# A change to a kernel

A Trainium2 kernel in raw Bass. Each change is traced through the code before it is run; then its result is given, and at the end why.

## The inputs

From the reference program:

~~~python
D_MODEL = 1024
BATCH = 1
SEQ = 256
DEPTH = 2
HEAD_DIM = 64
N_HEADS = D_MODEL // HEAD_DIM
SB_HEADS = N_HEADS // 4
DIL_HEADS = N_HEADS - SB_HEADS
DIL_PATTERNS = ((128, 1), (512, 4), (2048, 16))
DIL_GROUP_HEADS = DIL_HEADS // len(DIL_PATTERNS)
OUT_WIDTH = (SB_HEADS + DIL_GROUP_HEADS) * HEAD_DIM
BLOCK = 128
N_BUCKETS = 32
MAX_DISTANCE = 2048
D_FF = 2816
RWKV_HEAD = 64
RWKV_HEADS = D_MODEL // RWKV_HEAD
D_DECAY_LORA = 64
D_AAA_LORA = 64
D_GATE_LORA = 160
NORM_EPS = 1e-6
GN_EPS = 64e-5
NEG_INF = -1e30
N_EVEN = (DEPTH + 1) // 2
N_ODD = DEPTH // 2
D_PLE = 256
D_POOL = 512
D_CONV = D_MODEL - D_POOL
POOL_WINDOWS = (2, 4, 8, 16)
N_POOL_GROUPS = len(POOL_WINDOWS)
POOL_GROUP_DIM = D_POOL // N_POOL_GROUPS
CONV_WIDTH = 31
D_IN_PROJ = D_POOL + 2 * D_CONV
D_FF_DENSE = 2816
N_EXPERTS = 8
TOP_K = 2
D_FF_EXPERT = 3584
N_DENSE = (DEPTH + 1) // 2
N_MOE = DEPTH // 2
DEEPNORM_ALPHA = (2.0 * DEPTH) ** 0.25
DEEPNORM_BETA = (8.0 * DEPTH) ** -0.25
def setup_inputs(seed=0):
    out = dict(first_inputs(seed))
    for name, value in second_inputs(seed + 1).items():
        if name != "x":
            out[name + "_2"] = value
    return out
def setup_inputs(seed=0):
    import zlib
    import numpy as np
    out = dict(_drawn_inputs(seed))
    spreads = {}
    factors = {'attn_q_norm': 7.901,
     'attn_k_norm': 7.716,
     'rw_w1': 8.0,
     'rw_w2': 8.0,
     'rw_a2': 2.903,
     'rw_kk': 80.579,
     'rw_lnx_b': 8.0,
     'pool_scale_2': 23.347,
     'conv_b_2': 6.582,
     'conv_ln_g_2': 27.573,
     'conv_ln_b_2': 29.994}
    for name, (base, spread) in spreads.items():
        noise = np.random.default_rng([zlib.crc32(name.encode()), seed]).standard_normal(out[name].shape)
        drawn = base * np.exp(spread * noise) if base else spread * noise
        out[name] = __import__('jax').numpy.asarray(drawn.astype(out[name].dtype))
    for name, factor in factors.items():
        out[name] = (out[name] * factor).astype(out[name].dtype)
    return out
~~~

## The kernel

This version passes the check below. Parts that the changes do not touch are left out, as marked.

~~~python
from contextlib import ExitStack
import numpy as np
import concourse.bass as bass
from concourse import mybir
F32 = mybir.dt.float32
F32R = mybir.dt.float32r
ALU = mybir.AluOpType
ACT = mybir.ActivationFunctionType
AX_X = mybir.AxisListType.X
P = 128
D = 1024
T = 256
KT = D // P
TT = T // P
D_FF = 2816
D_FF_EXPERT = 3584
N_EXPERTS = 8
CHUNK = 256
# ... lines 19 to 42 left out
HALVES = 4
# ... lines 44 to 86 left out
    before = (row < col).astype(np.float32)
# ... lines 88 to 115 left out
def stream_order():
    order = []
    def several(name, first, n, split=True):
        order.extend((name, i, split) for i in range(first, first + n))
    def ffn(gate, up, down, first, n, before_last=None):
        for i in range(n + 1):
            if i < n:
                order.extend([(gate, first + i, True), (up, first + i, True)])
            if i == n and before_last is not None:
# ... lines 125 to 128 left out
    ffn("ffn_w_gate", "ffn_w_up", "ffn_w_down", 0, n_ffn)
    several("attn_w_in", 0, 12)
    several("attn_w_out", 0, 2)
    ffn("ffn_w_gate", "ffn_w_up", "ffn_w_down", n_ffn, n_ffn)
    ffn("ffn_w_gate", "ffn_w_up", "ffn_w_down", 2 * n_ffn, n_ffn)
# ... lines 134 to 140 left out
    ffn("ffn_w_gate", "ffn_w_up", "ffn_w_down", 3 * n_ffn, n_ffn)
    for layer in range(2):
# ... lines 143 to 148 left out
        if layer == 0:
            ffn("dense_w1_2", "dense_w3_2", "dense_w2_2", 0, n_ffn, ("ple_w_2", 0, True))
# ... lines 151 to 187 left out
class Kernel:
    def __init__(self, nc, ctx, dram, out):
# ... lines 190 to 203 left out
        self.w_hi, self.w_hi_scratch = sb_rounded("weights_hi", HALVES * HALF)
        self.w_lo, self.w_lo_scratch = sb_rounded("weights_lo", HALVES * HALF)
# ... lines 206 to 229 left out
        self.bank = [ctx.enter_context(nc.psum_tensor(f"bank{i}", [P, 512], F32)) for i in range(8)]
# ... lines 231 to 243 left out
        self.src_hi, self.src = track("source_hi_ready"), track("source_ready")
        self.all_src_hi, self.all_src = track("all_source_hi_ready"), track("all_source_ready")
        self.x_added, self.x_normed = track("x_added"), track("x_normed")
        self.norm_sums, self.norm_roots, self.normed = track("norm_sums"), track("norm_roots"), track("normed")
        self.ffn, self.all = FfnTracks(track, "ffn"), FfnTracks(track, "all")
# ... lines 249 to 273 left out
        self.half = {(*stream[n][:2], s): j for j, (n, s) in enumerate(self.halves)}
# ... lines 275 to 280 left out
        first = min(n for n, (name, _, _) in enumerate(self.stream) if name.startswith("exp_"))
        self.first_wide = first
        turn = [RAW_SLOTS + i for i in range(MORE_SLOTS)] + [(first - len(AFTER_MIXES) + i) % RAW_SLOTS for i in range(RAW_SLOTS)]
        self.slot, self.landing, self.before = [], [], []
# ... lines 285 to 314 left out
    def weights(self, j):
        at = slice((j % HALVES) * HALF, (j % HALVES + 1) * HALF)
        return self.w_hi[:, at], self.w_lo[:, at]
    def taken(self, name, i, part=1):
        return self.w_read, self.half[name, i, part] + 1
# ... lines 320 to 324 left out
def ahead(k, name, i, part, done, most=HALVES):
    n = k.unit[name, i]
    if part is None:
        before = [j for j, (m, _) in enumerate(k.halves) if m < n]
        upto = len(before) + HALVES
    else:
        upto = k.half[name, i, part] + most
# ... lines 332 to 334 left out
def split_hi(k, name, i, part=None, most=HALVES):
    for j in ahead(k, name, i, part, k.hi_done, most):
# ... lines 337 to 340 left out
        if j >= HALVES:
            k.act.wait_ge(k.w_read, j - HALVES + 1)
        k.act.copy(k.weights(j)[0], raw_half(k, j)).then_inc(k.w_hi_ready, 1)
        k.hi_done = j + 1
def split_lo(k, name, i, part=None, most=HALVES):
    for j in ahead(k, name, i, part, k.lo_done, most):
        hi, lo = k.weights(j)
        k.dve.wait_ge(k.w_hi_ready, j + 1)
        k.dve.tensor_tensor(lo, raw_half(k, j), hi.bitcast(F32), ALU.subtract).then_inc(k.w_ready, 1)
        k.lo_done = j + 1
def split_both(split, k, name, i):
    split(k, name, i, 0)
    split(k, name, i, 1)
def mm(k, dst, lhsT, rhs, start, stop, shared=False):
    return k.pe.matmul(dst, lhsT, rhs, start=start, stop=stop, skip_group_check=shared)
def mm3(k, dst, w, at, src, src_at, start, stop, shared, moving_weights=False):
    for i, (a, b) in enumerate(((0, 0), (0, 1), (1, 0))):
        lhsT, rhs = (src[b][:, src_at], w[a][:, at]) if moving_weights else (w[a][:, at], src[b][:, src_at])
        ins = mm(k, dst, lhsT, rhs, start and i == 0, stop and i == 2, shared)
    return ins
def source_hi(k, fill, i, piece, width=T, src_hi=None):
    src_hi = src_hi or k.src_hi
    k.act.copy(blk(k.source[0], i, width), piece).then_inc(*src_hi.step((fill, i)))
def source_lo(k, fill, i, piece, width=T, src_hi=None, src=None):
    src_hi, src = src_hi or k.src_hi, src or k.src
    k.dve.wait_ge(*src_hi.at((fill, i)))
    k.dve.tensor_tensor(blk(k.source[1], i, width), piece, blk(k.source[0], i, width).bitcast(F32),
                        ALU.subtract).then_inc(*src.step((fill, i)))
# ... lines 369 to 379 left out
def root_scalar(k, f, bank, n, eps):
    k.act.wait_ge(*k.norm_sums.at((f, "square")))
    k.act.activation(k.std[:, :], k.bank[bank][:, 0:T], ACT.Sqrt, bias=k.con(eps),
                     scale=1.0 / n).then_inc(*k.norm_roots.step((f, "std")))
# ... lines 384 to 438 left out
def token_norm_vector(k, f, z, centred, ready, by_halves=False):
# ... lines 440 to 447 left out
    def scale(q):
# ... lines 449 to 459 left out
    if by_halves:
# ... lines 461 to 464 left out
        scale(0)
        scale(2)
        spread(0)
        spread(1)
        scale(1)
        scale(3)
# ... lines 471 to 476 left out
    scale(0)
    stats(3)
    moments(1)
    scale(2)
    spread(1)
    scale(1)
    scale(3)
def token_norm_scalar(k, f, tt):
    n = TokenNorm(k)
    k.act.wait_ge(*k.normed.at((f, "moments", tt)))
    k.act.activation(n.std[tt], n.var[tt], ACT.Sqrt, bias=k.con("eps_ln"), scale=1.0)\
# ... lines 488 to 502 left out
def token_turned_scalar(k, f, banks, bias, high, step):
    for kt in range(KT):
        k.act.wait_ge(*k.norm_sums.at((f, "turned", kt // 2)))
        k.act.activation(high(kt), turned(k, banks, kt), ACT.Identity, bias=k.col(bias, f[1] * KT + kt),
                         scale=1.0).then_inc(*step(kt))
def turned_low_vector(k, fill, f, banks, bias, high, low, kt):
    k.dve.wait_ge(*k.src_hi.at((fill, kt | 1)))
    k.dve.scalar_tensor_tensor(low(kt), turned(k, banks, kt), k.col(bias, f[1] * KT + kt), high(kt).bitcast(F32),
                               ALU.add, ALU.subtract).then_inc(*k.src.step((fill, kt)))
def norm_to_x_vector(k, f, centred, order=(0, 1, 2, 3)):
    n = TokenNorm(k)
    _, bias = norm_rows(k, f)
    for q in order:
        tt, c = divmod(q, 2)
        k.dve.wait_ge(*k.normed.at((f, "centred", q)))
        k.dve.scalar_tensor_tensor(quarter(k.x, q), quarter(centred, q), n.rstd[tt], quarter(bias, c), ALU.mult, ALU.add)\
            .then_inc(*k.x_normed.step((f, q)))
def add_x_tensor(k, start):
    for q in range(4):
        mm(k, k.bank[q][:, :], k.con("alpha_ident"), quarter(k.x, q), start, False, True)
def split_x_scalar(k, fill, x_ready, f, src_hi=None):
# ... lines 524 to 531 stand in the diff
        ready(kt)
        mm(k, bank[:, :], w[0][:, at], k.source_pairs[:, 2 * kt * T:2 * (kt + 1) * T], kt == 0, False, True)
    k.pe.wait_ge(k.w_ready, j + 1)
    for kt, at in tiles:
        ins = mm(k, bank[:, 0:T], w[1][:, at], ffn_source(k, 0, kt), False, kt == KT - 1, True)
    return ins
def unit_banks(k, i):
    return [[k.bank[(4 if i else 0) + 2 * b + part] for part in range(2)] for b in range(2)]
def ffn_tensor(k, f, tr, names, first, n, late=False):
    gate_name, up_name, down_name = names
    for i in range(n):
        banks = unit_banks(k, i)
        for part, name in ((0, gate_name), (1, up_name)):
            for s in range(2):
                j = k.half[name, first + i, s]
                k.pe.wait_ge(k.w_hi_ready, j + 1)
                for b in range(2):
# ... lines 549 to 554 left out
                    ins = both_parts(k, banks[b][part], k.weights(j), j, tiles,
                                     lambda kt: k.pe.wait_ge(*k.src.at((f, kt))) if awaited else None)
# ... lines 557 to 563 left out
        if i > 0 and late:
            down_tensor(k, f, tr, down_name, first, i - 1, n)
        elif i > 0:
            down_tokens_tensor(k, f, tr, down_name, first, i - 1, n, True)
    if late:
        down_tensor(k, f, tr, down_name, first, n - 1, n)
    else:
        k.pe.wait_ge(*tr.hidden.at((f, n - 1, 1, "bank")))
        per_layer_input_tensor(k, 0)
        last_down_tokens_tensor(k, f, tr, down_name, first + n - 1, n - 1)
def down_tokens_tensor(k, f, tr, name, first, i, n, with_x=False):
    for b in range(2):
        j = k.half[name, first + i, b]
# ... lines 577 to 589 left out
def last_down_tokens_tensor(k, f, tr, name, u, i, taken=2):
    halves = [k.half[name, u, b] for b in range(2)]
    k.pe.wait_ge(k.w_ready, halves[1] + 1)
    k.pe.wait_ge(*tr.hidden.at((f, i, 1, "lo")))
    for q in range(4):
# ... lines 595 to 599 left out
        if q < 3 or not taken:
            ins.then_inc(*tr.down.step((f, q)))
    if taken:
        ins.then_inc(k.w_read, taken)
def down_tensor(k, f, tr, name, first, i, n):
    for b in range(2):
        j = k.half[name, first + i, b]
# ... lines 607 to 617 left out
def ffn_scalar(k, f, tr, names, first, n, late=False):
    gate_name, up_name, down_name = names
# ... lines 620 to 625 left out
        bank = unit_banks(k, i)[b][part]
        k.act.copy(blk(tile, 2 * (i % 2) + b), bank[:, T:2 * T]).then_inc(*tr.gates.step((f, i, b, ("gate", "up")[part])))
    for i in range(n):
        first_late = late and i == 0
        split_both(split_hi, k, gate_name, first + i)
        split_hi(k, up_name, first + i, 0)
        k.act.wait_ge(*k.taken(gate_name, first + i))
# ... lines 633 to 637 left out
        for b in range(2):
            k.act.wait_ge(*(tr.products.at((f, i)) if b == 0 else k.taken(up_name, first + i)))
# ... lines 640 to 643 left out
        for b in range(2):
            j = 2 * (i % 2) + b
            k.act.wait_ge(*tr.hidden.at((f, i, b, "product")))
            if i >= 2:
                k.act.wait_ge(*k.taken(down_name, first + i - 2))
            k.act.copy(blk(k.hidden[0], j), blk(k.act_buf, j)).then_inc(*tr.gates.step((f, i, b, "hi")))
        if i > 0:
            split_both(split_hi, k, down_name, first + i - 1)
    if late:
        split_both(split_hi, k, down_name, first + n - 1)
    else:
        split_hi(k, "ple_w_2", 0, 0)
        split_hi(k, down_name, first + n - 1, 0)
def ffn_vector(k, f, tr, names, first, n, late=False):
    gate_name, up_name, down_name = names
# ... lines 659 to 667 left out
    for i in range(n):
        split_both(split_lo, k, gate_name, first + i)
        split_lo(k, up_name, first + i, 0)
# ... lines 671 to 675 left out
        split_lo(k, up_name, first + i, 1)
# ... lines 677 to 686 left out
            j = 2 * (i % 2) + b
            piece = blk(k.act_buf, j)
            k.dve.wait_ge(*tr.gates.at((f, i, b, "silu")))
            k.dve.wait_ge(*tr.hidden.at((f, i, b, "up" if late else "bank")))
            k.dve.tensor_tensor(piece, piece, blk(k.xn, j), ALU.mult).then_inc(*tr.hidden.step((f, i, b, "product")))
        for b in range(2):
            j = 2 * (i % 2) + b
            k.dve.wait_ge(*tr.gates.at((f, i, b, "hi")))
            k.dve.tensor_tensor(blk(k.hidden[1], j), blk(k.act_buf, j), blk(k.hidden[0], j).bitcast(F32), ALU.subtract)\
                .then_inc(*tr.hidden.step((f, i, b, "lo")))
# ... lines 697 to 714 stand in the diff
DENSE_NAMES = ("dense_w1_2", "dense_w3_2", "dense_w2_2")
EXPERT_IN, EXPERT_DOWN = "exp_in_2", "exp_w2_2"
FFN_UNITS = D_FF // CHUNK
EXPERT_UNITS = D_FF_EXPERT // CHUNK
def half_ffn_tensor(k, which):
    ffn_tensor(k, f"half{which}", k.ffn, FFN_NAMES, which * FFN_UNITS, FFN_UNITS, True)
def half_ffn_scalar(k, which, before):
    f = f"half{which}"
    for i in range(KT):
        if before is not None:
# ... lines 725 to 728 left out
        elif i == 2:
            split_hi(k, "ffn_w_gate", 0, 0, 1)
        elif i == KT // 2:
            k.act.wait_ge(k.x_landed[1], 16)
        k.act.activation(ffn_source(k, 0, i), blk(k.x, i), ACT.Copy,
                         scale=k.col("ffn_norm", which * KT + i)).then_inc(*k.src_hi.step((f, i)))
    if which == 0:
        for most in (2, 3):
            split_hi(k, "ffn_w_gate", 0, 0, most)
    squares_scalar(k, f, k.x, KT, lambda i: None)
# ... lines 739 to 747 stand in the diff
        k.dve.scalar_tensor_tensor(ffn_source(k, 1, i), blk(k.x, i), k.col("ffn_norm", which * KT + i),
# ... lines 749 to 755 stand in the diff
    n = KT // 2
    k.pool.wait_ge(*k.norm_roots.at((f, "square", KT - 1)))
    while n > 0:
        k.pool.tensor_tensor(k.sq[:, 0:n * T], k.sq[:, 0:n * T], k.sq[:, n * T:2 * n * T], ALU.add)\
            .then_inc(*k.square_sum.step((f, n)))
        k.pool.wait_ge(*k.square_sum.at((f, n)))
        n //= 2
def project_tensor(k, name, i, bank, fill=None, tokens_first=False, between=None, blocks=1):
    for s in range(2):
        jh = k.half[name, i, s]
        k.pe.wait_ge(k.w_ready, jh + 1)
        for j in range(2):
            for k4 in range(KT // 2):
                kt = s * KT // 2 + k4
                if fill is not None and j == 0:
                    k.pe.wait_ge(*k.src.at((fill, kt // blocks)))
# ... lines 772 to 778 left out
        if s == 0 and between is not None:
# ... lines 780 to 862 left out
def attention_out_tensor(k, u, s, blocks):
    j = k.half["attn_w_out", u, s]
    k.pe.wait_ge(k.w_ready, j + 1)
    k.pe.wait_ge(*k.src.at(("merged", MERGED_AT + 2 * u + s)))
    at = slice((MERGED_AT + 2 * u + s) * T, (MERGED_AT + 2 * u + s + 1) * T)
    for c in blocks:
# ... lines 869 to 872 left out
    if KT - 1 in blocks:
        ins.then_inc(k.w_read, 1)
def token_sums_tensor(k):
    bank = k.bank[SUMS_BANK]
# ... lines 877 to 882 left out
    rows, block, bank = slice(HEAD * (h % 2), HEAD * (h % 2) + HEAD), h // 2, k.bank[h]
# ... lines 884 to 890 left out
    bank, plus, between = k.bank[h], a.slot[h][:, N_LOGIT:2 * N_LOGIT], a.slot[h][:, 2 * N_LOGIT:3 * N_LOGIT]
# ... lines 892 to 898 left out
    rows, bank, wt = slice(HEAD * (h % 2), HEAD * (h % 2) + HEAD), k.bank[h], a.slot[h][:, 3 * N_LOGIT:4 * N_LOGIT]
# ... lines 900 to 945 left out
def attention_scalar(k):
    a = AttentionTiles(k)
    for i in range(KT):
        k.act.wait_ge(*k.x_added.at(("half0", i)))
        k.act.activation(blk(k.source[0], i), blk(k.x, i), ACT.Copy, scale=k.col("mix_norm", i))\
            .then_inc(*k.src_hi.step(("attn", i)))
    squares_scalar(k, "attn", k.x, KT, lambda i: None)
    k.act.mul(a.minus, k.con("ident"), -1.0).then_inc(*k.at_act.step("minus"))
    for i in range(12):
        split_hi(k, "attn_w_in", i, 0)
        if i == 3:
            for h in range(SB_HEADS):
                soft = a.slot[h][:, 0:N_LOGIT]
                k.act.wait_ge(*k.at_act.at(("exp", h)))
                k.act.activation(soft, soft, ACT.Ln, bias=k.con("one"), scale=1.0).then_inc(*k.at_act.step(("ln", h)))
# ... lines 961 to 963 left out
        if i == 1:
            root_scalar(k, "attn", SUMS_BANK, D, "eps_rms")
            k.act.activation(a.std_of_token, k.bank[SUMS_BANK][:, T:T + TT], ACT.Sqrt, bias=k.con("eps_rms"), scale=1.0 / D)\
                .then_inc(*k.norm_roots.step(("attn", "std_of_token")))
        bank = k.bank[unit_bank(i)]
        if i in BY_TOKENS:
            k.act.wait_ge(*k.taken("attn_w_in", i))
# ... lines 971 to 973 left out
            for tt in range(TT):
                ins = k.act.activation(a.V[:, tt * D + block * T:tt * D + (block + 1) * T], bank[:, tt * T:(tt + 1) * T],
                                       ACT.Copy, scale=a.rstd_of_token[:, tt:tt + 1])
            ins.then_inc(*k.at_act.step(("unit", i)))
        elif i >= 2:
            k.act.wait_ge(*k.taken("attn_w_in", i))
# ... lines 980 to 983 left out
        if i == 2:
# ... lines 985 to 988 left out
            for h in range(SB_HEADS):
                soft = a.slot[h][:, 0:N_LOGIT]
                k.act.wait_ge(*k.at_act.at(("abs", h)))
                k.act.activation(soft, soft, ACT.Exp, scale=-1.0).then_inc(*k.at_act.step(("exp", h)))
# ... lines 993 to 997 left out
        for u in NORM_AFTER.get(i, ()):
# ... lines 999 to 1001 left out
            k.act.activation(a.norm_tiles(u)[0], k.bank[6 + u % 2][:, :], ACT.Sqrt, scale=1.0 / HEAD)\
# ... lines 1003 to 1025 left out
    for u in range(2):
        split_both(split_hi, k, "attn_w_out", u)
def dilated_exp_scalar(k, a, j):
    for tt in (1, 0):
        width, w4 = N_GROUPS * P * (tt + 1), a.task(j, tt)
        small = w4[:, 2 * N_GROUPS * T:2 * N_GROUPS * T + 4]
        k.act.wait_ge(*k.at_dve.at(("least", j, tt)))
        k.act.activation(w4[:, 0:width], w4[:, 0:width], ACT.Exp, bias=small[:, 1:2], scale=1.0,
                         accum_out=small[:, 2:3]).then_inc(*k.at_act.step(("exp", j, tt)))
def dilated_turn_scalar(k, a, j):
    for tt in (1, 0):
        n, pt = N_GROUPS * (tt + 1), a.task(j, tt)[:, N_GROUPS * T:2 * N_GROUPS * T]
        for p0 in range(0, n, 4):
            m = min(4, n - p0)
            k.act.wait_ge(*k.at_mm.at(("turned", j, tt, p0 // 4)))
            k.act.copy(pt[:, p0 * P:(p0 + m) * P], task_banks(k, j, tt)[p0 // 4][:, 0:m * P])\
                .then_inc(*k.at_act.step(("turned", j, tt, p0 // 4)))
# ... lines 1043 to 1048 stand in the diff
            .then_inc(*k.src.step(("attn", i)))
    for i in range(12):
        split_lo(k, "attn_w_in", i, 0)
        if i == 3:
            k.dve.wait_ge(k.tables_landed, 48)
            for h in range(SB_HEADS):
                soft, plus, between = (a.slot[h][:, n * N_LOGIT:(n + 1) * N_LOGIT] for n in range(3))
                k.dve.wait_ge(*k.at_act.at(("ln", h)))
                k.dve.scalar_tensor_tensor(plus, k.bank[h][:, 0:N_LOGIT], 0.0, soft, ALU.max, ALU.add)\
                    .then_inc(*k.at_dve.step(("plus", h)))
            for h in range(SB_HEADS):
# ... lines 1060 to 1071 left out
        split_lo(k, "attn_w_in", i, 1)
# ... lines 1073 to 1090 left out
                                       ALU.mult).then_inc(*k.at_dve.step(("normed", u)))
    dilated_share_vector(k, a, 0)
    dilated_logits_vector(k, a, 1)
    for i in range(2):
        source_lo(k, "merged", MERGED_AT + i, blk(a.merged, i))
    dilated_share_vector(k, a, 1)
    dilated_logits_vector(k, a, 2)
    dilated_share_vector(k, a, 2)
    dilated_logits_vector(k, a, 3)
    source_lo(k, "merged", MERGED_AT + 2, blk(a.merged, 2))
    dilated_share_vector(k, a, 3)
# ... lines 1102 to 1110 stand in the diff
        k.dve.scalar_tensor_tensor(blk(k.x, c), k.bank[OUT_BANKS[c // 2]][:, (c % 2) * T:(c % 2 + 1) * T], 1.0, blk(k.x, c),
                                   ALU.mult, ALU.add).then_inc(*k.x_added.step(("attn", c)))
def dilated_logits_vector(k, a, j):
    for tt in (1, 0):
        n_keys = P * (tt + 1)
        width, per_bank = N_GROUPS * n_keys, min(N_GROUPS, 512 // n_keys)
        w4 = a.task(j, tt)
        small = w4[:, 2 * N_GROUPS * T:2 * N_GROUPS * T + 4]
        off = (j * N_GROUPS * N_LOGIT) + (0 if tt == 0 else N_GROUPS * P)
        k.dve.wait_ge(*k.at_mm.at(("logits", j, tt)))
# ... lines 1121 to 1197 left out
        earlier = RW_USES[n - 4]
# ... lines 1199 to 1211 left out
def rwkv_project_tensor(k, t, use, name, u, which):
    w = k.raw_unit(name, u)
    k.pe.wait_ge(*k.landed(k.unit[name, u]))
    bank = claim_bank(k, (use, u))
    for j in range(2):
        for kt in range(KT):
            if j == 0 and u == 0:
                k.pe.wait_ge(*k.rw_dve.at((which, kt)))
            ins = mm(k, bank[:, j * T:(j + 1) * T], w[:, kt * CHUNK + j * P:kt * CHUNK + (j + 1) * P],
                     blk(t.xm[which], kt), kt == 0, kt == KT - 1)
# ... lines 1222 to 1226 left out
    bank = claim_bank(k, ("norm", u))
# ... lines 1228 to 1232 left out
    bank = claim_bank(k, ("inv", u))
# ... lines 1234 to 1238 left out
    bank = claim_bank(k, ("bonus", u))
# ... lines 1240 to 1243 left out
    bank = claim_bank(k, ("turn", u))
# ... lines 1245 to 1255 left out
        bank = claim_bank(k, ("gate", c // 2))
# ... lines 1257 to 1263 left out
def wo_tensor(k, t, u, blocks):
    w = k.raw_unit("rw_wo", u)
    if 0 in blocks:
        k.pe.wait_ge(*k.landed(k.unit["rw_wo", u]))
        claim_bank(k, ("wo", u))
    for kt in blocks:
# ... lines 1270 to 1300 left out
def rwkv_tensor(k):
# ... lines 1302 to 1306 left out
    for i, which in enumerate((MIX_W, MIX_A)):
        for kt in range(KT):
            k.pe.wait_ge(*k.rw_dve.at((which, kt)))
            ins = mm(k, use_bank(k, ("lora", i))[0:HEAD, 0:T], w_in[:, (i * KT + kt) * HEAD:(i * KT + kt + 1) * HEAD],
                     blk(t.xm[which], kt), kt == 0, kt == KT - 1)
# ... lines 1312 to 1343 left out
    for blocks in (range(KT - 2 * PAIRS, KT - PAIRS), range(KT - PAIRS, KT)):
        for v in range(4):
            for _ in wo_tensor(k, t, v, blocks):
# ... lines 1347 to 1370 left out
def rwkv_scalar(k):
# ... lines 1372 to 1380 left out
    for i, (dst, offset) in enumerate(((t.ld, "rw_w0"), (t.a, "rw_a0"))):
        for c in range(0, KT, 2):
            n = 4 * i + c // 2
            k.act.wait_ge(*(k.raw_taken.at(("lora_out", 0)) if n == 7 else k.rw_mm.at(("out", n))))
            for j in range(2):
                ins = k.act.activation(blk(dst, c + j), use_bank(k, ("out", n))[:, j * T:(j + 1) * T], ACT.Sigmoid,
                                       bias=k.col(offset, c + j), scale=1.0)
# ... lines 1388 to 1393 left out
    for u in range(UNITS):
        k.act.wait_ge(*ve.at(("before", u)))
        k.act.activation(unit_of(t.grow, u), unit_of(t.cum, u), ACT.Exp, scale=DECAY_SCALE)
        k.act.activation(unit_of(t.ld, u), unit_of(t.ld, u), ACT.Exp, scale=DECAY_SCALE)
        k.act.activation(unit_of(t.cum, u), unit_of(t.cum, u), ACT.Exp, scale=-DECAY_SCALE)\
# ... lines 1399 to 1482 left out
def rwkv_vector(k):
# ... lines 1484 to 1492 left out
    def mixed(which):
        for kt in range(KT):
            dve.scalar_tensor_tensor(blk(t.xm[which], kt), blk(t.xx, kt), k.col("rw_mix", which * KT + kt),
                                     blk(k.xn, kt), ALU.mult, ALU.add).then_inc(*k.rw_dve.step((which, kt)))
# ... lines 1497 to 1528 left out
    split_lo(k, "rw_wo", 3)
# ... lines 1530 to 1548 left out
N_MAT = 2 * TT
C = RW_CHUNK
QUADRANTS = ((0, 0), (1, 1), (0, 1), (1, 0))
def half_columns(z, size, which):
    return z.rearrange("p (q w b) -> p q w b", w=2, b=size)[:, :, which, :]
# ... lines 1554 to 1559 left out
        first, second = t.homes[slot]
# ... lines 1561 to 1571 left out
        self.S = [t.states[:, (slot * 4 + i) * HEAD:(slot * 4 + i + 1) * HEAD] for i in range(4)]
# ... lines 1573 to 1585 left out
def pair_tensor(k, t, kt, slot):
# ... lines 1587 to 1593 left out
    for s in range(TT):
        for i, src in enumerate((z.bt, z.kt_)):
            for h, c in QUADRANTS:
                at = (2 * s + i) * P
                mm(k, z.b[h][part(c), at:at + P].rearrange("p (w t) -> p w t", w=2), src[part(h), chunk_columns(s, c)],
# ... lines 1599 to 1613 left out
    for li, size in enumerate(LEVELS):
# ... lines 1615 to 1629 left out
        elif 1 < li < 4:
            dst, src = (("BH", z.bt), ("KH", z.kt_))[li - 2]
            pe.wait_ge(*g.at((kt, dst)))
            for s in range(TT):
                ins = pe.transpose(b1[:, s * P:(s + 1) * P], src[:, s * P:(s + 1) * P], ident)
# ... lines 1635 to 1696 left out
def pair_scalar(k, t, kt, slot):
# ... lines 1698 to 1732 left out
    act.activation(z.y2, b0[:, 0:T], ACT.Sqrt, bias=k.con("eps_gn"), scale=1.0 / HEAD).then_inc(*a.step((kt, "std")))
    yield
def pair_vector(k, t, kt, slot):
# ... lines 1736 to 1741 left out
    for h in range(2):
        half = 2 * N_MAT * C
        dve.wait_ge(*p.at((kt, "sc", 1, 1, h, 1 - h)))
        dve.tensor_tensor(z.sc_cols[:, h * half:(h + 1) * half].rearrange("p (m x) -> p m x", m=N_MAT),
# ... lines 1746 to 1757 left out
    earlier = finish_vector(k, t, kt - PAIRS, slot) if kt >= PAIRS else None
    for li, size in enumerate(LEVELS):
        last = li == len(LEVELS) - 1
        if earlier is not None:
# ... lines 1762 to 1821 left out
def pair_gpsimd(k, t, kt, slot):
# ... lines 1823 to 1826 left out
    def hat(src, name):
        src3 = src.rearrange("p (c t) -> p c t", t=C)
# ... lines 1829 to 1885 left out
def mixer_tensor(k, layer):
    t = MixerTiles(k)
    f = ("conv", layer)
    for q, u in enumerate(IN_ORDER):
        if q >= 4:
            k.pe.wait_ge(*k.mix_act.at((layer, "in", q - 4)))
        project_tensor(k, "w_in_2", 6 * layer + u, 4 + q % 4, ("mix", layer) if q == 0 else None, blocks=1 + layer)
# ... lines 1893 to 1919 left out
    for half in range(2):
        j = k.half["conv_pw_2", layer, half]
        k.pe.wait_ge(k.w_ready, j + 1)
        for c in range(4):
            for k2 in range(2):
                kt = 2 * half + k2
                if c == 0:
                    k.pe.wait_ge(*k.src.at((f, kt)))
# ... lines 1928 to 1933 left out
    halves = [k.half["w_out_2", 4 * layer + 3, s] for s in range(2)]
# ... lines 1935 to 1944 left out
def mixer_out_tensor(k, layer, v, s, fill):
    j, kt = k.half["w_out_2", 4 * layer + v, s], 2 * v + s
    k.pe.wait_ge(k.w_ready, j + 1)
    k.pe.wait_ge(*k.src.at((fill, 3 if v < 2 else 1)))
# ... lines 1949 to 1954 left out
def mixer_scalar(k, layer):
# ... lines 1956 to 1959 left out
    if layer == 0:
        split_x_scalar(k, ("mix", 0), k.x_added, "half3")
        norm_rows_load(k, ("ln2", 0))
    norm_rows_load(k, ("ln1", layer))
    for q, u in enumerate(IN_ORDER):
        split_both(split_hi, k, "w_in_2", 6 * layer + u)
        bank, two = k.bank[4 + q % 4], slice(2 * (u % 2) * T, 2 * (u % 2) * T + 2 * T)
        k.act.wait_ge(*k.taken("w_in_2", 6 * layer + u))
# ... lines 1968 to 1976 left out
    for g in range(4):
        k.act.wait_ge(*(k.mix_mm.at((layer, "pool", g)) if g < 3 else k.raw_taken.at(("pool_w_2", layer))))
        k.act.activation(blk(k.source[0], g), k.bank[g][:, 0:T], ACT.Copy, scale=k.col("pool_scale_2", layer * 4 + g))\
            .then_inc(*k.src_hi.step((("pool", layer), g)))
# ... lines 1981 to 1988 left out
    for g in range(4):
        k.act.wait_ge(*k.mix_dve.at((layer, "scaled", g)))
        k.act.activation(blk(t.y, g), blk(t.y, g), ACT.Silu, bias=k.col("conv_ln_b_2", layer * 4 + g), scale=1.0)\
            .then_inc(*k.mix_act.step((layer, "silu", g)))
        k.act.wait_ge(*k.mix_act.at((layer, "silu", g)))
        k.act.copy(blk(k.source[0], 4 + g), blk(t.y, g)).then_inc(*k.src_hi.step((f, g)))
    split_hi(k, "w_out_2", 4 * layer + 1, 1)
    split_both(split_hi, k, "conv_pw_2", layer)
    k.act.wait_ge(*k.taken("conv_pw_2", layer))
    for u in range(2):
        k.act.copy(blk(k.source[0], 2 + u, 2 * T), k.bank[6 + u][:, :]).then_inc(*k.src_hi.step((("point", layer), u)))
    split_both(split_hi, k, "w_out_2", 4 * layer + 2)
    k.act.wait_ge(k.p_landed, 16 * (layer + 1))
    k.act.copy(k.p_parts[0], p_tile(k)).then_inc(*k.src_hi.step(("p", layer)))
# ... lines 2003 to 2008 left out
    if layer == 0:
        token_turned_scalar(k, f, LN1_BANKS, "ln1_b_2", lambda i: ffn_source(k, 0, i), lambda i: k.src_hi.step(("dense", i)))
# ... lines 2011 to 2022 left out
                    k.dve.wait_ge(*k.mix_dve.at((layer, "v", g)))
                    ins = k.dve.tensor_scalar(y, tap, w, k.col("conv_b_2", layer * 4 + g), ALU.mult, ALU.add)
                else:
                    k.dve.wait_ge(*k.mix_dve.at((layer, "tap", g, j - 1)))
                    ins = k.dve.scalar_tensor_tensor(y, tap, w, y, ALU.mult, ALU.add)
                ins.then_inc(*k.mix_dve.step((layer, "tap", g, j)))
                yield
def some(steps, n):
    for _ in range(n):
        next(steps, None)
# ... lines 2033 to 2039 stand in the diff
        split_lo(k, "w_in_2", 6 * layer + u, 0)
        some(taps, 8 if q > 3 else 0)
        split_lo(k, "w_in_2", 6 * layer + u, 1)
        some(taps, 8 if q == 4 else 0)
        if u >= 4:
            k.dve.wait_ge(*k.mix_act.at((layer, "in", q)))
            for g in (2 * (u - 4), 2 * (u - 4) + 1):
                k.dve.tensor_tensor(t.vp[:, g, PAD_CONV:VP], blk(t.val, g), blk(t.gate, g), ALU.mult)\
                    .then_inc(*k.mix_dve.step((layer, "v", g)))
    some(taps, 2 * (CONV_WIDTH - TE_TAPS) - 24)
    split_lo(k, "pool_w_2", layer)
    for g in range(4):
        k.dve.wait_ge(*k.src_hi.at((("pool", layer), g)))
        k.dve.scalar_tensor_tensor(blk(k.source[1], g), k.bank[g][:, 0:T], k.col("pool_scale_2", layer * 4 + g),
                                   blk(k.source[0], g).bitcast(F32), ALU.mult, ALU.subtract)\
            .then_inc(*k.src.step((("pool", layer), g)))
    some(taps, 2 * (CONV_WIDTH - TE_TAPS))
    split_lo(k, "w_out_2", 4 * layer, 0)
# ... lines 2058 to 2065 left out
    split_lo(k, "w_out_2", 4 * layer, 1)
# ... lines 2067 to 2070 left out
    split_lo(k, "w_out_2", 4 * layer + 1, 0)
    for g in range(4):
        k.dve.wait_ge(*k.src_hi.at((f, g)))
        k.dve.tensor_tensor(blk(k.source[1], 4 + g), blk(t.y, g), blk(k.source[0], 4 + g).bitcast(F32), ALU.subtract)\
            .then_inc(*k.src.step((f, g)))
    split_lo(k, "w_out_2", 4 * layer + 1, 1)
    split_both(split_lo, k, "conv_pw_2", layer)
    for u in range(2):
        source_lo_wide(k, ("point", layer), u, 2 + u, k.bank[6 + u][:, :])
    split_both(split_lo, k, "w_out_2", 4 * layer + 2)
    k.dve.wait_ge(*k.src_hi.at(("p", layer)))
    k.dve.tensor_tensor(k.p_parts[1], p_tile(k), k.p_parts[0].bitcast(F32), ALU.subtract).then_inc(*k.src.step(("p", layer)))
    split_lo(k, "w_out_2", 4 * layer + 3, 0)
    f = ("ln1", layer)
    token_norm_vector(k, f, lambda q: k.bank[q][:, :], t.z,
                      lambda q: k.dve.wait_ge(*(k.mix_mm.at((layer, "out", q)) if q < 3 else k.taken("w_out_2", 4 * layer + 3))))
# ... lines 2087 to 2091 left out
def source_lo_wide(k, fill, i, at, piece):
    k.dve.wait_ge(*k.src_hi.at((fill, i)))
    k.dve.tensor_tensor(blk(k.source[1], at, 2 * T), piece, blk(k.source[0], at, 2 * T).bitcast(F32), ALU.subtract)\
        .then_inc(*k.src.step((fill, i)))
def mixer_gpsimd(k, layer):
    t = MixerTiles(k)
    if layer == 0:
        k.pool.wait_ge(*k.x_added.at(("rwkv", KT - 1)))
        k.pool.wait_ge(k.w_ready, k.half["ffn_w_up", 3 * FFN_UNITS, 1] + 1)
# ... lines 2101 to 2131 left out
def per_layer_input_tensor(k, layer, taken=1):
    for s in range(2):
        j = k.half["ple_w_2", layer, s]
        k.pe.wait_ge(k.w_ready, j + 1)
        k.pe.wait_ge(*k.src.at(("p", layer)))
# ... lines 2137 to 2141 left out
        if taken == 1 or s == 1:
            ins.then_inc(k.w_read, taken)
def gate_products_tensor(k, layer, u, s, tt):
    c, j, ins = u // 2, k.half["ple_gate_w_2", 4 * layer + u, s], None
# ... lines 2146 to 2151 left out
def per_layer_tensor(k, layer):
    f = ("ln2", layer)
    token_norm_tensor(k, f, (dense_z, moe_z)[layer](k), gate_turn_banks(layer))
    for u in range(3):
        for s in range(2):
            k.pe.wait_ge(k.w_ready, k.half["ple_gate_w_2", 4 * layer + u, s] + 1)
            if u < 2:
                k.pe.wait_ge(*k.src.at((f, 3 if u == 0 else 5 + 2 * s)))
# ... lines 2160 to 2162 left out
    k.pe.wait_ge(k.w_ready, k.half["ple_gate_w_2", 4 * layer + 3, 1] + 1)
# ... lines 2164 to 2183 left out
def per_layer_scalar(k, layer):
# ... lines 2185 to 2189 left out
    token_turned_scalar(k, f, banks, "ln2_b_2", lambda i: blk(k.source[0], i), lambda i: k.src_hi.step((f, i)))
    for u in range(4):
        if u < 3:
            split_both(split_hi, k, "ple_gate_w_2", 4 * layer + u)
        else:
            split_hi(k, "ple_gate_w_2", 4 * layer + u, 0)
        if u % 2:
            for tt in range(TT):
                q = 2 * tt + u // 2
                k.act.wait_ge(*(k.ple_mm.at(layer) if u == 3 and tt == 0 else k.taken("ple_gate_w_2", 4 * layer + u)))
                k.act.activation(quarter(gate, q), k.bank[GATE_BANKS[layer][q]][:, :], ACT.Sigmoid)\
                    .then_inc(*k.ple_act.step((layer, q)))
    if layer == 0:
        for pair in range(KT // 2):
            k.act.wait_ge(*k.mix_mm.at(("x", pair)))
            k.act.copy(blk(k.source[0], pair, 2 * T), k.bank[banks[pair]][:, :]).then_inc(*k.src_hi.step((("mix", 1), pair)))
def per_layer_vector(k, layer):
    gate, prod = per_layer_tiles(k)
    f, z, banks = ("ln2", layer), (dense_z, moe_z)[layer](k), gate_turn_banks(layer)
    if layer == 0:
        u = FFN_UNITS - 1
        token_norm_vector(k, f, lambda q: k.bank[q][:, :], z,
                          lambda q: k.dve.wait_ge(*tokens_done(k, "dense", k.ffn, DENSE_NAMES[2], u, q)))
    else:
        token_norm_vector(k, f, lambda q: quarter(z, q), z, lambda q: None, True)
    for kt in range(KT):
        turned_low_vector(k, f, f, banks, "ln2_b_2", lambda i: blk(k.source[0], i), lambda i: blk(k.source[1], i), kt)
        if kt == 3:
            split_lo(k, "ple_gate_w_2", 4 * layer, 0, 2)
    norm_to_x_vector(k, f, z, (0, 2, 1, 3))
    for u in range(4):
        if u < 3:
            split_both(split_lo, k, "ple_gate_w_2", 4 * layer + u)
        else:
            split_lo(k, "ple_gate_w_2", 4 * layer + u, 0)
# ... lines 2225 to 2234 left out
    if layer == 0:
        for pair in range(KT // 2):
            source_lo_wide(k, ("mix", 1), pair, pair, k.bank[banks[pair]][:, :])
# ... lines 2238 to 2242 left out
        self.logits, self.order, self.first, self.second = (small[:, i * TT * E:(i + 1) * TT * E] for i in range(4))
# ... lines 2244 to 2247 left out
        self.earlier, self.ramp = k.arena[:, 4352:4352 + P], k.arena[:, 4352 + P:4352 + 2 * P]
# ... lines 2249 to 2274 left out
    first, second = t.chosen[:, 0:E], t.chosen[:, E:2 * E]
    ones, bank = k.con("ones"), k.bank[4]
# ... lines 2277 to 2306 left out
        chained(k.dve.tensor_reduce(i1, eq, AX_X, ALU.min), ("first", n))
# ... lines 2308 to 2340 left out
    before = k.hi_done, k.lo_done
# ... lines 2342 to 2352 left out
    after = k.hi_done, k.lo_done
# ... lines 2354 to 2357 left out
def all_products_tensor(k, i):
    tr = k.all
    banks = [k.bank[4 + 2 * (i % 2)], k.bank[5 + 2 * (i % 2)]]
    for q in range(4):
        j = k.half[EXPERT_IN, 2 * i + q // 2, q % 2]
# ... lines 2363 to 2399 left out
def all_scalar(k):
# ... lines 2401 to 2408 left out
    for i in range(KT):
        source_hi(k, "all", i, blk(k.sq, i), src_hi=k.all_src_hi)
    n = E * EXPERT_UNITS
    tr = k.all
    for i in range(n):
        for u in (2 * i, 2 * i + 1):
            split_both(split_hi, k, EXPERT_IN, u)
        for b in range(2):
            j = 2 * (i % 2) + b
            piece = blk(k.act_buf, j)
            k.act.wait_ge(*(tr.products.at(("all", i)) if b == 0 else k.taken(EXPERT_IN, 2 * i + 1)))
# ... lines 2420 to 2423 left out
            if i >= 2:
                k.act.wait_ge(*k.taken(EXPERT_DOWN, i - 2))
            k.act.copy(blk(k.hidden[0], j), piece).then_inc(*tr.gates.step(("all", i, b, "hi")))
        if i > 0:
            split_both(split_hi, k, EXPERT_DOWN, i - 1)
    last_splits(k, split_hi, 2)
    last_splits(k, split_hi)
def all_vector(k):
    t = MoeTiles(k)
    k.dve.wait_ge(*k.own_dve.at(("gathered", 0, 3)))
    for i in range(KT):
        source_lo(k, "all", i, blk(k.sq, i), src_hi=k.all_src_hi, src=k.all_src)
    k.dve.wait_ge(*k.spread_act.at(E - 2))
    n = E * EXPERT_UNITS
    tr = k.all
    for i in range(n):
        for u in (2 * i, 2 * i + 1):
            split_both(split_lo, k, EXPERT_IN, u)
# ... lines 2442 to 2452 left out
        if i > 0:
            split_both(split_lo, k, EXPERT_DOWN, i - 1)
    last_splits(k, split_lo, 2)
# ... lines 2456 to 2462 left out
    last_splits(k, split_lo)
# ... lines 2464 to 2511 left out
        bank, at = banks.next(sc.at(("back", e))), e % 2 * P
# ... lines 2513 to 2518 left out
def own_gather_scalar(k, t, p, spare):
    mt, sc = k.own_mm, k.own_act
    if p >= 2:
        k.act.wait_ge(*k.taken(EXPERT_IN, 2 * (2 * p - 2) * EXPERT_UNITS - 1))
# ... lines 2523 to 2529 left out
        bank = k.bank[6 + spare % 2]
# ... lines 2531 to 2545 left out
def own_gather_vector(k, t, p):
    if p >= 2:
        k.dve.wait_ge(*k.taken(EXPERT_IN, 2 * (2 * p - 2) * EXPERT_UNITS - 1))
# ... lines 2549 to 2552 left out
def own_tensor(k):
# ... lines 2554 to 2558 left out
    def products(n, part):
        e, i = divmod(n, EXPERT_UNITS)
        bank = k.bank[4 + n % 2]
        for s in range(2):
            j = k.half[EXPERT_IN, 2 * n + part, s]
# ... lines 2564 to 2575 left out
        bank = spare_bank(ve.at(("hidden", n)))
# ... lines 2577 to 2579 left out
    def down(n):
        e, i = divmod(n, EXPERT_UNITS)
        y0 = 2 * (e % 2)
        for s in range(2):
            j = k.half[EXPERT_DOWN, n, s]
# ... lines 2585 to 2593 left out
    def last_down():
        halves = [k.half[EXPERT_DOWN, last, s] for s in range(2)]
# ... lines 2596 to 2606 left out
        bank, group = spare_bank(ve.at(("z", g, u))), SCATTERED[g]
# ... lines 2608 to 2636 left out
def own_scalar(k):
# ... lines 2638 to 2640 left out
    def turn(n, spare):
        spare += 1
        k.act.wait_ge(*mt.at(("turned", n)))
        if n >= 2:
            k.act.wait_ge(*k.taken(EXPERT_DOWN, n - 2))
        k.act.copy(blk(k.hidden[0], n % 2), k.bank[6 + spare % 2][:, 0:T]).then_inc(*sc.step(("hidden", n)))
        return spare
    def down(n):
        e, i = divmod(n, EXPERT_UNITS)
        if n < last:
            split_both(split_hi, k, EXPERT_DOWN, n)
        else:
            last_splits(k, split_hi)
        if i == EXPERT_UNITS - 1:
            k.act.wait_ge(*(k.taken(EXPERT_DOWN, n) if n < last else mt.at("y0")))
# ... lines 2656 to 2658 left out
            for c in range(2):
                if c == 1 and n == last:
                    k.act.wait_ge(*k.taken(EXPERT_DOWN, n))
                k.act.activation(t.y_own[e % 2][0][:, c * 512:(c + 1) * 512], k.bank[2 * (e % 2) + c][:, :], ACT.Copy,
                                 scale=t.own_gate[e % 4]).then_inc(*sc.step(("y", e, c)))
    last = E * EXPERT_UNITS - 1
    for n in range(last + 1):
        e, i = divmod(n, EXPERT_UNITS)
        split_both(split_hi, k, EXPERT_IN, 2 * n)
        if n > 0:
            spare = turn(n - 1, spare)
        split_both(split_hi, k, EXPERT_IN, 2 * n + 1)
        k.act.wait_ge(*k.taken(EXPERT_IN, 2 * n + 1))
# ... lines 2672 to 2684 left out
def own_vector(k):
# ... lines 2686 to 2709 left out
    for n in range(last + 1):
        e, i = divmod(n, EXPERT_UNITS)
        split_both(split_lo, k, EXPERT_IN, 2 * n)
        if n > 0:
            spare = turn(n - 1, spare)
        split_both(split_lo, k, EXPERT_IN, 2 * n + 1)
# ... lines 2716 to 2720 left out
        if n > 0:
            split_both(split_lo, k, EXPERT_DOWN, n - 1)
# ... lines 2723 to 2730 left out
    last_splits(k, split_lo)
# ... lines 2732 to 2737 left out
def tensor_program(k):
# ... lines 2739 to 2747 left out
    ffn_tensor(k, "dense", k.ffn, DENSE_NAMES, 0, FFN_UNITS)
# ... lines 2749 to 2753 left out
def scalar_program(k):
# ... lines 2755 to 2768 left out
    ffn_scalar(k, "dense", k.ffn, DENSE_NAMES, 0, FFN_UNITS)
    per_layer_scalar(k, 0)
    mixer_scalar(k, 1)
    moe_scalar(k)
    per_layer_scalar(k, 1)
    for q in (0, 2, 1, 3):
        tt, c = divmod(q, 2)
        k.act.wait_ge(*k.x_added.at((("ple", 1), q)))
        k.act.dma_start(k.out[tt * P:(tt + 1) * P, c * WIDE:(c + 1) * WIDE], quarter(k.x, q)).then_inc(k.out_written, 16)
    k.act.wait_ge(k.out_written, 16 * 4)
def vector_program(k, tile_limit):
# ... lines 2780 to 2787 stand in the diff
    ffn_vector(k, "dense", k.ffn, DENSE_NAMES, 0, FFN_UNITS)
    per_layer_vector(k, 0)
    mixer_vector(k, 1)
    moe_vector(k, tile_limit)
    per_layer_vector(k, 1)
def gpsimd_program(k):
    half_ffn_gpsimd(k, 0)
    attention_gpsimd(k)
    half_ffn_gpsimd(k, 1)
    half_ffn_gpsimd(k, 2)
# ... lines 2798 to 2807 left out
def sync_program(k):
    for n, (name, i, _) in enumerate(k.stream):
        if (name, i) in AFTER_MIXES:
            k.sp.wait_ge(*k.raw_taken.at(AFTER_MIXES[name, i][0:2]))
        elif k.before[n] is not None:
            before_name, before_i, split = k.stream[k.before[n]]
            if split:
                k.sp.wait_ge(k.w_ready, k.half[before_name, before_i, 1] + 1)
# ... lines 2816 to 2821 left out
        src = k.dram[name][i]
        rows, cols = src.shape
        if n == 0:
            k.sp.dma_start(k.raw_slots[0][:, 0:HALF], src[:, 0:HALF]).then_inc(k.first_landed, 16)
            k.sp.dma_start(k.raw_slots[0][:, HALF:UNIT], src[:, HALF:UNIT]).then_inc(k.slot_landed[0], 16)
            continue
        k.sp.dma_start(k.raw_slots[k.slot[n]][0:rows, 0:cols], src).then_inc(k.slot_landed[k.slot[n]], 16)
# ... lines 2829 to 2851 left out
def lay_out(inp):
# ... lines 2853 to 2870 left out
    for name in ("ffn_w_down", "attn_w_out", "dense_w2_2", "exp_w2_2", "ple_w_2", "w_out_2"):
# ... lines 2872 to 2898 left out
def kernel(**inputs):
# ... lines 2900 to 2903 left out
    dram = {name: nc.dram_tensor(f"in_{name}", a.shape, mybir.dt.from_np(a.dtype), kind="ExternalInput").ap()
# ... lines 2905 to 2909 left out
~~~

## The check

Each version is built for the chip and then run in the instruction-level simulator with its race detector on. The run must end, and the outputs must be finite and agree with the reference within bounds. A version can fail by a data race, a semaphore race, a deadlock, NaN or inf, wrong values, a read of memory that it has not written, or a refusal by the build. The simulator fills memory that was never written with NaN and refuses most reads of bytes that still belong to an earlier tile. The race detector takes semaphore waits and drains, with what follows from them, as order. Queue order serves between TensorE's matmuls and transposes, except in the row-tile case below; on another engine it does not order a compute instruction's write after an earlier compute instruction's read, whatever the distance. It also counts as data races, when nothing orders them, two engines on one PSUM bank and 32-partition quadrant, reads included; two matmuls from different row tiles of one tiling mode into one bank and quadrant; and two Pool instructions in which different Q7 cores both read or both write the same 16 partitions, the cores being counted from each operand's start partition. A wait on an engine's compute instruction covers its earlier compute instructions. Most reads of SBUF or PSUM bytes last written under another tensor's name are refused, padding included.

## Change 1, to the kernel above

~~~diff
--- before.py
+++ after.py
@@ -524,8 +524,10 @@
     for i in range(KT):
         k.act.wait_ge(*x_ready.at((f, i)))
         source_hi(k, fill, i, blk(k.x, i), src_hi=src_hi)
-def split_x_vector(k, fill, src_hi=None, src=None):
+def split_x_vector(k, fill, src_hi=None, src=None, residual=None):
     for i in range(KT):
+        if residual is not None and i % (KT // 2) == 0:
+            residual(range(i, i + KT // 2))
         source_lo(k, fill, i, blk(k.x, i), src_hi=src_hi, src=src)
 def both_parts(k, bank, w, j, tiles, ready):
     for kt, at in tiles:
@@ -697,18 +699,21 @@
         if i > 0:
             split_both(split_lo, k, down_name, first + i - 1)
     if late:
-        split_both(split_lo, k, down_name, first + n - 1)
+        split_lo(k, down_name, first + n - 1, 0)
+        split_lo(k, down_name, first + n - 1, 1, HALVES - 1)
     else:
         split_lo(k, "ple_w_2", 0, 0)
         split_lo(k, down_name, first + n - 1, 0)
 def down_done(k, f, tr, names, first, n, c):
     return tr.down.at((f, c // 2)) if c < KT - 2 else k.taken(names[2], first + n - 1)
-def residual_vector(k, f, tr, names, first, n, scale):
-    for c in range(KT):
+def residual_vector(k, f, tr, names, first, n, scale, blocks=range(KT)):
+    for c in blocks:
         if c % 2 == 0:
             k.dve.wait_ge(*down_done(k, f, tr, names, first, n, c))
         k.dve.scalar_tensor_tensor(blk(k.x, c), k.bank[c // 2][:, (c % 2) * T:(c % 2 + 1) * T], scale, blk(k.x, c),
                                    ALU.mult, ALU.add).then_inc(*k.x_added.step((f, c)))
+def half_ffn_residual(k, which, blocks):
+    residual_vector(k, f"half{which}", k.ffn, FFN_NAMES, which * FFN_UNITS, FFN_UNITS, 0.5, blocks)
 def tokens_done(k, f, tr, name, u, q):
     return tr.down.at((f, q)) if q < 3 else k.taken(name, u)
 FFN_NAMES = ("ffn_w_gate", "ffn_w_up", "ffn_w_down")
@@ -739,9 +744,13 @@
     if which == 0:
         k.act.wait_ge(k.consts_landed, 16)
     ffn_scalar(k, f, k.ffn, FFN_NAMES, which * FFN_UNITS, FFN_UNITS, True)
-def half_ffn_vector(k, which):
+def half_ffn_vector(k, which, residual=None):
     f = f"half{which}"
     for i in range(KT):
+        if residual is not None and i % (KT // 2) == 0:
+            residual(range(i, i + KT // 2))
+        if which == 1 and i == 3:
+            k.dve.wait_ge(*k.taken("attn_w_out", 1))
         if which == 0 and i == 2:
             split_lo(k, "ffn_w_gate", 0, 0, 1)
         k.dve.wait_ge(*k.src_hi.at((f, i)))
@@ -749,7 +758,6 @@
                                    ffn_source(k, 0, i).bitcast(F32), ALU.mult, ALU.subtract)\
             .then_inc(*k.src.step((f, i)))
     ffn_vector(k, f, k.ffn, FFN_NAMES, which * FFN_UNITS, FFN_UNITS, True)
-    residual_vector(k, f, k.ffn, FFN_NAMES, which * FFN_UNITS, FFN_UNITS, 0.5)
 def half_ffn_gpsimd(k, which):
     squares_gpsimd(k, f"half{which}")
 def squares_gpsimd(k, f):
@@ -1043,6 +1051,8 @@
 def attention_vector(k):
     a = AttentionTiles(k)
     for i in range(KT):
+        if i % (KT // 2) == 0:
+            half_ffn_residual(k, 0, range(i, i + KT // 2))
         k.dve.wait_ge(*k.src_hi.at(("attn", i)))
         k.dve.scalar_tensor_tensor(blk(k.source[1], i), blk(k.x, i), k.col("mix_norm", i),
                                    blk(k.source[0], i).bitcast(F32), ALU.mult, ALU.subtract)\
@@ -1102,9 +1112,9 @@
     source_lo(k, "merged", MERGED_AT + 3, blk(a.merged, 3))
     split_both(split_lo, k, "attn_w_out", 0)
     split_lo(k, "attn_w_out", 1, 0)
-    for c in range(KT):
+def attention_residual(k, blocks):
+    for c in blocks:
         if c == KT - 2:
-            split_lo(k, "attn_w_out", 1, 1)
             k.dve.wait_ge(*k.taken("attn_w_out", 1))
         elif c % 2 == 0:
             k.dve.wait_ge(*k.at_mm.at(("out", c // 2)))
@@ -2033,7 +2043,7 @@
 def mixer_vector(k, layer):
     t = MixerTiles(k)
     if layer == 0:
-        split_x_vector(k, ("mix", 0))
+        split_x_vector(k, ("mix", 0), residual=lambda blocks: half_ffn_residual(k, 3, blocks))
     k.dve.wait_ge(*k.mix_pool.at((layer, "zeroed")))
     taps = taps_vector(k, t, layer)
     for q, u in enumerate(IN_ORDER):
@@ -2780,8 +2790,9 @@
     k.dve.memset(k.mean[:, 0:1], 0.0).then_inc(k.start_zero, 1)
     half_ffn_vector(k, 0)
     attention_vector(k)
-    half_ffn_vector(k, 1)
-    half_ffn_vector(k, 2)
+    half_ffn_vector(k, 1, lambda blocks: attention_residual(k, blocks))
+    half_ffn_vector(k, 2, lambda blocks: half_ffn_residual(k, 1, blocks))
+    half_ffn_residual(k, 2, range(KT))
     rwkv_vector(k)
     half_ffn_vector(k, 3)
     mixer_vector(k, 0)
~~~

### Trace

1. Hunks in order.
- `split_x_vector` gains `residual`, called at i=0 and i=4 for blocks 0..3 and 4..7.
- `ffn_vector` (late) replaces `split_both` by part 0, then part 1 with `HALVES - 1`: tracks `w_hi_ready`, `w_ready`.
- `residual_vector` gains `blocks`; `half_ffn_residual` wraps it: `k.x`, banks 0..3, `x_added`.
- `half_ffn_vector` gains `residual` and, for half 1 at i=3, a wait on `taken("attn_w_out", 1)`; its closing residual goes away.
- `attention_vector` starts with half 0's residual, in two parts.
- The attention residual becomes `attention_residual`, without `split_lo(attn_w_out, 1, 1)`.
- `mixer_vector` passes half 3's residual; `vector_program` wires halves 1 and 2, and calls half 2's whole residual before `rwkv_vector`.

2. Last splits of a late FFN. Call the last down half L. `split_lo(..., 0)` has upto (L-1)+4 = L+3, so by its end lo is made up to L+2, clipped by unseen lines 332-334. The second call has upto L+3 and adds nothing. Are both down halves split? Yes, L is below L+3. Does L+3 get its lo? Before half 2, half L+1 is gate part 0, and `split_lo(k, gate_name, first + i)` through `split_both` reaches L+4. For attention, `split_lo(k, "attn_w_in", i, 0)` does the same. After half 2, `split_lo(k, "rw_wo", 3)` has upto of all earlier halves plus 4. The delay of `w_ready` leaves no half behind.

3. Removed `split_lo(attn_w_out, 1, 1)`. With h the half (1,0), the retained `split_lo(k, "attn_w_out", 1, 0)` has upto h+4, so h+1, which is (1,1), is split before the residual. PE's wait in `attention_out_tensor`, `w_ready >= j + 1`, can be met. The new wait at i=3 on `w_read` therefore needs only PE work already enabled. No cycle appears here.

4. Circular waits between ACT and DVE. In half 2, DVE runs the residual for c=0..3 (steps `x_added` (half1, 0..3)), then waits `src_hi` (half2, 0). ACT produces that from block 0; its wait on `x_added` lies in left-out lines 725-728. DVE i=0..3 needs only ACT i=0..3, hence x blocks 0..3. At i=4 the residual steps blocks 4..7 before `src_hi` (half2, 4) is awaited. In the mixer the printed `k.act.wait_ge(*x_ready.at((f, i)))` has the same shape. The `x_added` order stays 0..7 in each phase. No deadlock.

5. DVE reading its own x. In `source_lo` and in the FFN split, DVE first waits `src_hi` for the block; in the mixer and attention ACT waited `x_added` for that block, so the residual write is complete. That closes the read after write, which the Trainium skill's VectorE page says queue position alone would not.

6. Source tiles. Half 1's wait at i=3 guards `ffn_source(k, 1, 3)` against PE still reading the merged sources. `MERGED_AT` and `ffn_source` are in left-out lines, so whether i=0..2 need the wait too cannot be settled. In the other phases, DVE's wait on `tr.down` (f, 0) covers earlier PE instructions, the gate and up products that read the source among them.

7. PSUM readers moved later. Formerly every residual read of banks 0..3 came before the first `src` step of the next phase, so PE's wait on `src` (next, 0) covered all of them. Now `src` (next, 0..3) are stepped before the reads for c=4..7, that is banks 2 and 3. Which banks does PE write after waiting only for kt 0..3?

8. Mixer after half 3: `project_tensor(..., 4 + q % 4, ...)` writes bank 4 first. Banks 2 and 3 are not touched by it while the residual runs. Attention after half 0 writes `unit_bank(0)`, whose definition is left out; undecided. Half 1 after attention depends on `OUT_BANKS`, also left out.

9. Half 2 after half 1 is fully printed on banks. `unit_banks(k, 0)` gives `k.bank[0 + 2 * b + part]`: b=0 is banks 0, 1; b=1 is banks 2, 3. In `ffn_tensor`, i=0, part=0 (gate), s=0: PE waits `w_hi_ready`, then loops b=0 and b=1. With b=0 it waits `src` (half2, kt) for the tiles of this half and writes bank 0. In `both_parts`, `kt == 0` starts a group and `kt == KT - 1` stops it, so a weight half carries four kt, matching four blocks each, though the tiles line itself is left out. With b=1 it writes `k.bank[2]`, starting with `kt == 0`.

10. Does another wait hold PE? `both_parts` waits `w_ready >= j + 1` for gate half L+1, whose lo was made by the end of half 1's closing split (step 2). So that is met before the residual. The s=1 half, which would wait `src` (half2, 4..7), comes only after both b of s=0. Meanwhile DVE, after stepping `src` (half2, 3), enters the residual for 4..7: c=4 and c=5 read `k.bank[c // 2]` = bank 2.

11. So PE's start matmul into bank 2 and DVE's reads of bank 2 have no printed order. DVE's `down_done` wait orders it after half 1's down matmuls only. PE's newest knowledge of DVE is `src` (half2, 3), which precedes the reads. Lines 549-554 are left out and could hold another wait; in the version before, the `src` wait alone was sufficient. Both engines touch all partitions, hence the same bank and quadrants, which the Trainium skill's PSUM page calls a collision; the start matmul could also overwrite sums not yet added to x.

12. Names and legality. `half_ffn_residual` reads `FFN_NAMES` only when called, after definition. `attention_residual` uses `k`, `OUT_BANKS` and globals only. Operands of each instruction are unchanged, so the build has no new reason to refuse.

13. Weighing. Splits, semaphores and x ordering close. The open fault is the half 1 to half 2 handover: PE's gate products into bank 2 against the delayed residual reads of bank 2. It shows as unordered access on any schedule, before values are compared. The forecast is a data race on PSUM, with some doubt left to unseen lines 549-554.

Verdict before the run: it fails with a data race (chance of passing: 24 in 100).

### Result

The version failed with a data race.

~~~text
PsumBankConflict: PSUM bank conflict (core 0): DVE READ(bank0) and the earlier PE WRITE(bank0) both use PSUM bank 0, partitions 0-31, and nothing orders them: the earlier instruction is PE instruction #2043 and engine DVE is only synchronized with PE instructions through #2042.
Prior Instruction I-2433 :  PE Matmult wait:S[source_ready]>=21 out=[dt.float32@bank0_set:[[512, 128], [1, 512]]] in=[dt.float32r@source_set:[[4096, 128], [1, 512]], dt.float32r@weights_hi_set+2048:[[4096, 128], [1, 128]]] start_tensor_calc=True stop_tensor_calc=False tile_size=(128, 128) tile_position=(0, 0) 
Current Instruction I-41661 : DVE TensorScalarPtr wait:S[attn_products_done]>=49 out=[dt.float32@x_T_set+1024:[[2048, 128], [1, 256]]] in=[dt.float32@bank0_set:[[512, 128], [1, 256]], 1, dt.float32@x_T_set+1024:[[2048, 128], [1, 256]]] op0=AluOpType.mult reverse0=False op1=AluOpType.add reverse1=False apply_transpose=False is_tensor_scalar_addr=False is_scalar_tensor_tensor=True is_tensor_tensor_scan=False negate_second_output=False  update:S[x_added]++1
~~~

## Trying a fix

PE's matmul waits `source_ready` >= 21: 8 steps for half 0, 8 for attention, 4 merged, then `src` (half1, 0). It starts half 1's first gate group in bank 0. DVE's read of bank 0 writes `x_T_set+1024`, block 4 at 256 columns each, so `OUT_BANKS[2]` is bank 0. The new `residual(range(i, i + KT // 2))` puts blocks 4..7 after the steps (half1, 0..3), so PE's source wait no longer covers them. Step 8 left this handover open. Half 1 to half 2 has the same slip in bank 2, as step 11 says. PE must wait for `x_added`: the last attention block before half 1, since the other `OUT_BANKS` are unseen, and (half1, 5) before bank 2. DVE's two-part order stays.

~~~diff
--- before.py
+++ after.py
@@ -549,4 +549,6 @@
                 k.pe.wait_ge(k.w_hi_ready, j + 1)
                 for b in range(2):
+                    if (f, i, part, s, b) == ("half2", 0, 0, 0, 1):
+                        k.pe.wait_ge(*k.x_added.at(("half1", 5)))
                     if s == 0 and i >= 2:
                         k.pe.wait_ge(*tr.hidden.at((f, i - 1, b, ("gate_sum", "bank")[part])))
@@ -723,4 +725,6 @@
 EXPERT_UNITS = D_FF_EXPERT // CHUNK
 def half_ffn_tensor(k, which):
+    if which == 1:
+        k.pe.wait_ge(*k.x_added.at(("attn", KT - 1)))
     ffn_tensor(k, f"half{which}", k.ffn, FFN_NAMES, which * FFN_UNITS, FFN_UNITS, True)
 def half_ffn_scalar(k, which, before):
~~~

Both waits put the late residual reads before PE's writes. No cycle shows: DVE needs only completed down or output products and ACT's first four sources, none of which waits for the held gate matmuls. Blocks 6 and 7 of half 1 use bank 3, which PE writes only after source step 7. Half 0 to attention ran without complaint, and the mixer starts in bank 4. Left-out lines might still hide a source-tile or bank conflict later. Chance of passing: 81 in 100.

The patched version passed the check.

The run confirms that both waits can be met and that no further fault follows in the simulator; the patched version was not run on a chip. The patch cures the fault. It orders more than the reported pair needs: half 1's first gate matmul now waits for all eight attention blocks, while for bank 0 a wait on block 5 would do. Blocks 6 and 7 are awaited because the rest of `OUT_BANKS` is not printed. The bank 2 wait was not tested alone. DVE's two-part order stays.

## Why change 1 failed

The check's PSUM rule decides: two engines on one bank and quadrant need an order, reads included. Before the change DVE stepped `src` (half1, 0) after the whole attention residual, so PE's source wait covered every read.

The fault is real on a chip too (not run). The Trainium skill's PSUM page says a TensorE write and a VectorE read colliding there raise `PSUM_COLLISION` and spoil data; a start matmul that comes first also overwrites unread sums.

The trace in hindsight. The forecast was right, but the pair named first was not the reported one. Steps 7 and 9 to 11 found the mechanism, delayed reads against a start matmul freed by an early `src` step, at the half 1 to half 2 handover.

Step 7 is false for attention: "reads for c=4..7, that is banks 2 and 3"; the message shows block 4 reading bank 0. Step 13, "The open fault is the half 1 to half 2 handover", missed the earlier one at half 1.

Step 8 left that open on the unprinted `OUT_BANKS`; the message settles it for block 4. Step 10 rested on left-out lines. No run reported the bank 2 fault. The patched version closes it too, with PE's wait on `x_added` (half1, 5) before that bank.

To carry over. When a PSUM evacuation is split around the semaphore steps that release the next matmuls, list for each handover which banks and quadrants those matmuls write once the early steps are made, and check that every earlier read of them comes before the step that the matmul waits for, or is covered by another wait.
